# A change to a kernel

A Trainium2 kernel in Tile. Each change is traced through the code before it is run; then its result is given, and at the end why.

## The inputs

From the reference program:

~~~python
D_MODEL = 1024
BATCH = 1
SEQ = 256
DEPTH = 2
GRID_W = 64
CTX_LEN = 256
EPS = 1e-6
ROPE_THETA = 10000.0
A_HEADS = 4
A_DH = 64
A_W = A_HEADS * 2 * A_DH
Q_BLOCK = 128
B_GROUPS = 4
B_GW = 128
B_W = B_GROUPS * B_GW
POOL_WINDOWS = (2, 4, 8, 16)
C_HEADS = 8
C_DH = 64
C_W = C_HEADS * C_DH
NA_ROWS = 8
NA_COLS = 16
D_GROUPS = 4
D_GW = 128
D_W = D_GROUPS * D_GW
CHUNK = 128
N_BRANCH = 4
FFN_HIDDEN = ((8 * D_MODEL // 3 + 255) // 256) * 256
OFF_AQ = 0
OFF_AK = OFF_AQ + A_W
OFF_AV = OFF_AK + A_W
OFF_B = OFF_AV + A_W
OFF_CQ = OFF_B + B_W
OFF_CK = OFF_CQ + C_W
OFF_CV = OFF_CK + C_W
OFF_DU = OFF_CV + C_W
OFF_DV = OFF_DU + D_W
OFF_G = OFF_DV + D_W
IN_COLS = OFF_G + N_BRANCH * D_MODEL
BRANCH_WIDTHS = (A_W, B_W, C_W, D_W)
MIX_W = A_W + B_W + C_W + D_W
kernel_name = 'hybrid_gated_branch_diffusion_block'
_drawn_inputs = setup_inputs
def setup_inputs(seed: int = 0) -> dict:
    key = jax.random.key(seed)
    ks = jax.random.split(key, 24)
    f32 = jnp.float32
    D = D_MODEL
    L = DEPTH
    def nrm(k, shape, scale):
        return jax.random.normal(k, shape, f32) * scale
    return {
        'x': nrm(ks[0], (BATCH, SEQ, D), 1.0),
        'c': nrm(ks[1], (BATCH, D), 1.0),
        'ctx': nrm(ks[2], (BATCH, CTX_LEN, D), 1.0),
        'c_ctx': nrm(ks[3], (D,), 1.0),
        'w_mod': nrm(ks[4], (L, D, 6 * D), 0.5 * D ** -0.5),
        'b_mod': nrm(ks[5], (L, 6 * D), 0.02),
        'norm1_g': 1.0 + nrm(ks[6], (L, D), 0.02),
        'w_in': nrm(ks[7], (L, D, IN_COLS), D ** -0.5),
        'a_qk_g': 1.0 + nrm(ks[8], (L, 2, A_DH), 0.02),
        'a_lambda': nrm(ks[9], (L, 4, A_DH), 0.1),
        'a_subln_g': 1.0 + nrm(ks[10], (L, 2 * A_DH), 0.02),
        'b_pool_w': nrm(ks[11], (L, B_GROUPS, B_GW, B_GW), B_GW ** -0.5),
        'b_pool_s': 1.0 + nrm(ks[12], (L, B_W), 0.1),
        'c_qk_g': 1.0 + nrm(ks[13], (L, 2, C_DH), 0.02),
        'c_rpb': nrm(ks[14], (L, C_HEADS, 2 * NA_ROWS - 1, 2 * NA_COLS - 1), 0.5),
        'd_vn_g': 1.0 + nrm(ks[15], (L, D_W), 0.02),
        'd_ws': nrm(ks[16], (L, D_GROUPS, CHUNK, CHUNK), CHUNK ** -0.5),
        'd_bs': 1.0 + nrm(ks[17], (L, D_GROUPS, CHUNK), 0.02),
        'w_branch': nrm(ks[18], (L, MIX_W, D), A_W ** -0.5),
        'w_out': nrm(ks[19], (L, D, D), D ** -0.5),
        'norm2_g': 1.0 + nrm(ks[20], (L, D), 0.02),
        'w_gu': nrm(ks[21], (L, D, 2 * FFN_HIDDEN), D ** -0.5),
        'w_down': nrm(ks[22], (L, FFN_HIDDEN, D), FFN_HIDDEN ** -0.5),
    }
def setup_inputs(seed=0):
    import zlib
    import numpy as np
    out = dict(_drawn_inputs(seed))
    spreads = {}
    factors = {'norm1_g': 5.513,
     'a_qk_g': 8.0,
     'a_lambda': 8.0,
     'a_subln_g': 64.0,
     'b_pool_s': 2.809,
     'c_qk_g': 8.0,
     'c_rpb': 8.0,
     'd_vn_g': 8.0,
     'd_bs': 8.0,
     'norm2_g': 7.14}
    for name, (base, spread) in spreads.items():
        noise = np.random.default_rng([zlib.crc32(name.encode()), seed]).standard_normal(out[name].shape)
        drawn = base * np.exp(spread * noise) if base else spread * noise
        out[name] = __import__('jax').numpy.asarray(drawn.astype(out[name].dtype))
    for name, factor in factors.items():
        out[name] = (out[name] * factor).astype(out[name].dtype)
    return out
~~~

## The kernel

This version passes the check below. Parts that the changes do not touch are left out, as marked.

~~~python
import math
from contextlib import ExitStack
from itertools import islice
import numpy as np
import concourse.bass as bass
import concourse.tile as tile
from concourse import mybir
from concourse._compat import with_exitstack
F32 = mybir.dt.float32
F32R = mybir.dt.float32r
I32 = mybir.dt.int32
BF16 = mybir.dt.bfloat16
# ... lines 13 to 17 left out
P = 128
D = 1024
KD = D // P
SEQ = 256
CTX = 256
DEPTH = 2
GRID_W = 64
EPS = 1e-6
HID = 2816
NHT = HID // P
POOL_WINDOWS = (2, 4, 8, 16)
COL_A, COL_B, COL_C, COL_DU, COL_DV, COL_G = 0, 1536, 2048, 3584, 4096, 4608
OFF_AQ, OFF_AK, OFF_AV, OFF_CQ, OFF_CK, OFF_CV, OFF_DV = range(0, 7 * 512, 512)
OFF_B, OFF_DU, OFF_G = 0, 512, 1024
MASKED = -1.0e30
N_SLOT = 13
@with_exitstack
def hybrid_block(ctx: ExitStack, tc: tile.TileContext, t: dict, out: bass.AP):
# ... lines 36 to 38 left out
    wraw = ctx.enter_context(tc.tile_pool(name="wraw", bufs=4))
    wsp = ctx.enter_context(tc.tile_pool(name="wsp", bufs=3))
    slot = ctx.enter_context(tc.tile_pool(name="slot", bufs=N_SLOT))
    tmp = ctx.enter_context(tc.tile_pool(name="tmp", bufs=4))
    atp = ctx.enter_context(tc.tile_pool(name="atp", bufs=6))
    ptp = ctx.enter_context(tc.tile_pool(name="ptp", bufs=4))
    stk = ctx.enter_context(tc.tile_pool(name="stk", bufs=1))
# ... lines 46 to 57 left out
    def quad(name, shape):
        return ptp.tile(shape, F32, tag="q", name=name)
# ... lines 60 to 62 left out
        return atp.tile([P, 512], F32, tag="at", name=name)
    def new_slot(name, dt=F32):
        return slot.tile([P, 4, 512], dt, tag="S", name=name)
# ... lines 66 to 68 left out
    def new_pair(name, n_tok):
        if n_tok > SEQ:
            return new_slot(name + "_hi", F32R), new_slot(name + "_lo", F32R)
        both = slot.tile([P, 2, 4, SEQ], F32R, tag="S", name=name)
# ... lines 73 to 75 left out
    def weave(main, *fillers):
        owed = [0.0] * len(fillers)
        for _ in main:
            for n, (f, rate) in enumerate(fillers):
                owed[n] += rate
                while owed[n] >= 1.0:
                    owed[n] -= 1.0
                    if next(f, 0) is None:
                        continue
                    owed[n] = -1.0e9
    def drain(f):
        for _ in f:
            pass
    deferred = []
    def defer(f, wait):
        deferred.append([wait, f])
# ... lines 92 to 102 left out
    def lo_of(o, full, hi):
        return nc.vector.tensor_tensor(o, full, hi.bitcast(F32), op=ALU.subtract)
# ... lines 105 to 132 left out
        h = smb.tile([P, 32], F32, tag="nh", name="nr_h")[:, :n]
# ... lines 134 to 137 left out
        for _ in range(3):
# ... lines 139 to 150 left out
                wf = wraw.tile([P, 1024], F32, tag="wraw", name="w_mod")
# ... lines 152 to 165 left out
    def first_load(part):
        ws = []
        for k0 in range(0, KD, 4):
            w = slot.tile([P, 2, 4, 256], F32, tag="S", name="w_mod0")
            for v in range(2):
                nc.sync.dma_start(w[:, v], t["w_mod"][k0 // 4, 4 * v + part])
            ws.append(w)
        return ws
    def first_conditioning(part, ws):
        ps = aux("ps_mod")
        for k in range(KD):
            for v in range(2):
                j = 64 * v + 32 * (k % 2)
                mm(ps[j:j + 32, :256], csil[:, k, :], ws[k // 4][:, v, k % 4, :], k < 2, k >= KD - 2)
# ... lines 180 to 185 left out
        k0 = 2 * part
        for s in range(2):
            nc.vector.tensor_tensor(mcol[0][:, 0:2, s, k0:k0 + 2], view[:, s], bcol[0][:, 0:2, k0:k0 + 2], op=ALU.add)
    def gate_row(l, vec, s):
        g = quad("gate_row", [P, 2, 512])
        r = mscr[l, vec // 3, s * D:(s + 1) * D].rearrange("(o h n) -> o h n", o=1, h=2)
        nc.sync.dma_start(g, r.to_broadcast([P, 2, 512]))
        return g
    def split_weights(src, into=None):
        _, nk, nc_ = src.shape
        raw = wraw.tile([P, 1024], F32, tag="wraw", name="w_raw")
        rv = raw[:, :nk * nc_].rearrange("p (k n) -> p k n", k=nk)
        nc.sync.dma_start(rv, src)
        if into is None:
            hi = wsp.tile([P, 1024], F32R, tag="whi", name="w_hi")
            lo = wsp.tile([P, 1024], F32R, tag="wlo", name="w_lo")
            hv = hi[:, :nk * nc_].rearrange("p (k n) -> p k n", k=nk)
            lv = lo[:, :nk * nc_].rearrange("p (k n) -> p k n", k=nk)
        else:
            hv, lv = into
# ... lines 206 to 217 stand in the diff
            k0, hv, lv = held[order[n]]
            for i in group:
                for k in range(2):
                    ah, al = act(k0 + k, i)
                    mm(banks[i], ah, hv[:, k, :], n == 0 and k == 0, False)
                    mm(banks[i], ah, lv[:, k, :], False, False)
                    mm(banks[i], al, hv[:, k, :], False, n == n_k // 2 - 1 and k == 1)
                if n == n_k // 2 - 1:
                    consume(i, banks[i])
        up = list(range(n_k // 2))
        late = up[-2:] if pairs else []
        for n in up:
            into = kept() if first is not None and given is None and n < n_k // 2 - 2 else None
            hv, lv = split_weights(w[n, col // 512], into) if given is None else given[n]
            held.append((2 * n, hv, lv))
            flush(len(groups[0]) // 2)
            if n not in late:
                products(n, groups[0], up)
            yield
        for i in groups[0] if late else []:
            for n in late:
                products(n, [i], up)
            yield
        for group in groups[1:]:
            for n in up:
                flush(len(group) // 2)
                products(n, group, up[::-1] if not ahead else up)
                yield
    def by_token_wide(w, col, act, n_k, tiles, consume):
        banks = {i: bank(f"pw{i}") for i in tiles}
        for n in range(n_k // 2):
            c0 = col // 256
            raw = wraw.tile([P, 1024], F32, tag="wraw", name="w_raw")
            nc.sync.dma_start(raw.rearrange("p (c k n) -> p c k n", c=2, k=2),
                              w[n // 2, c0:c0 + 2, :, n % 2 * 2:n % 2 * 2 + 2].rearrange("c p k n -> p c k n"))
            hi = wsp.tile([P, 1024], F32R, tag="whi", name="w_hi")
            lo = wsp.tile([P, 1024], F32R, tag="wlo", name="w_lo")
            nc.scalar.copy(hi, raw)
            lo_of(lo, raw, hi)
            hv, lv = (x.rearrange("p (c k n) -> p c k n", c=2, k=2) for x in (hi, lo))
# ... lines 258 to 269 left out
    def split_pair(w, cols, n, kept=False, later=False):
# ... lines 271 to 274 left out
    def split_pair_now(w, cols, n, kept, later):
        raw = wraw.tile([P, 1024], F32, tag="wraw", name="w_raw")
# ... lines 277 to 279 left out
        if kept:
            both = slot.tile([P, 2, 1024], F32R, tag="S", name="keep")
            hi, lo = both[:, 0], both[:, 1]
        else:
            hi = wsp.tile([P, 1024], F32R, tag="whi", name="w_hi")
            lo = wsp.tile([P, 1024], F32R, tag="wlo", name="w_lo")
# ... lines 286 to 291 left out
    def by_token_pair(w, cols, act, n_k, tiles, consume, first=None, given=()):
        groups = [tiles] if first is None else [first, [i for i in tiles if i not in first]]
        banks = {i: bank(f"pg{i}") for i in tiles}
        held = []
        def products(n, group, begin, end):
            hv, lv = held[n]
            for i in group:
                o = banks[i].rearrange("p (c n) -> p c n", c=2)
                for k in range(2):
                    ah, al = act(2 * n + k, i)
                    mm(o, ah, hv[:, :, k, :], begin and k == 0, False)
                    mm(o, ah, lv[:, :, k, :], False, False)
                    latest[0] = mm(o, al, hv[:, :, k, :], False, end and k == 1).ins
                if end:
                    consume(i, banks[i])
        up = list(range(n_k // 2))
        for n in up:
            if n < len(given):
                held.append(given[n])
            else:
                held.append(split_pair(w, cols, n))
            flush(1)
            products(n, groups[0], n == 0, n == up[-1])
            yield
        for group in groups[1:]:
            for n in up:
                flush(1)
                products(n, group, n == 0, n == up[-1])
                yield
    def by_feature(w, col, act, n_k, n_tok, consume):
        ps = [bank(f"pf{j}")[:, :n_tok] for j in range(2)]
        for k0 in range(0, n_k, 4):
            hv, lv = split_weights(w[k0 // 4, col // 256])
            flush(2 if n_tok > SEQ else 1)
            for j in range(2):
                feature_products(ps[j], hv, lv, act, k0, n_k, j, 0, n_tok)
# ... lines 328 to 330 left out
    def feature_products(o, hv, lv, act, k0, n_k, j, a, b, begin=None, end=None):
        c = slice(j * P, (j + 1) * P)
        begin = k0 == 0 if begin is None else begin
        end = k0 + 4 == n_k if end is None else end
        for k in range(4):
            ah, al = act(k0 + k)
# ... lines 337 to 352 stand in the diff
                    feature_products(banks[n][j], hv, lv, act, k0, 8, j, SEQ, n_tok)
                yield
        for n, k0, hv, lv in held[::-1]:
            flush(2 if n_tok > SEQ else 1)
            for j in range(2):
                feature_products(banks[n][j], hv, lv, act, k0, 8, j, 0, SEQ, k0 == 4, k0 == 0)
            if n == 0 and k0 == 0:
                for m, (_, _, consume) in enumerate(cols):
                    for j in range(2):
                        consume(j, banks[m][j])
            yield
    def modulated(l, g_name, v_shift, v_scale, res):
        gcol = small("gcol", KD)
        nc.sync.dma_start(gcol, t[g_name][l])
        hs, ls = [], []
        n, ms, a = {}, {}, {}
        def squares(s, i, hf):
            if hf == 0:
                ms[s, i] = asmall("ms", 2)
# ... lines 372 to 383 stand in the diff
                ls.extend(new_slot(f"h_lo{i}", F32R) for i in range(2))
            if s not in a:
                a[s] = asmall("mod_a", KD)
            ka, kb = ks[0], ks[-1] + 1
            nc.vector.scalar_tensor_tensor(a[s][:, ka:kb], mcol[l][:, v_scale, s, ka:kb], 1.0, gcol[:, ka:kb], op0=ALU.add, op1=ALU.mult)
            for k0 in ks[::2]:
                pt = aux("ps_nT")
                for u in range(2):
                    for i in range(2):
                        nc.tensor.transpose(pt[:, u * 256 + i * P:u * 256 + (i + 1) * P], n[s, i][:, (k0 + u) * P:(k0 + u + 1) * P], ident)
                full = work("h_full")
                for u in range(2):
                    nc.scalar.activation(full[:, u * 256:(u + 1) * 256], pt[:, u * 256:(u + 1) * 256], AF.Identity,
                                         bias=mcol[l][:, v_shift, s, k0 + u:k0 + u + 1], scale=a[s][:, k0 + u:k0 + u + 1])
                fv = full.rearrange("p (u n) -> p u n", u=2)
                hd = hs[k0 // 4][:, k0 % 4:k0 % 4 + 2, s * 256:(s + 1) * 256]
                ld = ls[k0 // 4][:, k0 % 4:k0 % 4 + 2, s * 256:(s + 1) * 256]
                nc.scalar.copy(hd, fv)
                lo_of(ld, fv, hd)
        def put_tile(s, i, ks):
# ... lines 404 to 406 left out
            if s not in a:
                a[s] = asmall("mod_a", KD)
                nc.vector.scalar_tensor_tensor(a[s], mcol[l][:, v_scale, s], 1.0, gcol, op0=ALU.add, op1=ALU.mult)
            pts = [aux("ps_nT")[:, :2 * P] for _ in range(2)]
            full = work("h_full")
            t0 = s * 256 + i * P
            hd = hs[ks[0] // 4][:, :, t0:t0 + P]
            part = lambda u: (full[:, u * P:(u + 1) * P], pts[u // 2][:, u % 2 * P:(u % 2 + 1) * P],
                              a[s][:, ks[u]:ks[u] + 1], mcol[l][:, v_shift, s, ks[u]:ks[u] + 1])
            def turn():
                for u in range(4):
                    nc.tensor.transpose(part(u)[1], n[s, i][:, ks[u] * P:(ks[u] + 1) * P], ident)
# ... lines 419 to 423 left out
                for u in range(2, 4):
                    o, x, scale, shift = part(u)
                    nc.vector.scalar_tensor_tensor(o, x, scale, shift.to_broadcast([P, P]), op0=ALU.mult, op1=ALU.add)
            fv = full.rearrange("p (u n) -> p u n", u=4)
# ... lines 428 to 433 stand in the diff
    def moving_of(hs, ls, n_tok):
        return lambda k: (hs[k // 4][:, k % 4, :n_tok], ls[k // 4][:, k % 4, :n_tok])
    def qk_consumer(name, qk, op, row, which=None, wait=2, groups=((0, 1, 2, 3),)):
        ready = {}
        def consume(i, ps):
            group = [g for g in groups if i in g][0]
            n = awork("qn")
            nc.scalar.copy(n, ps)
            sq = work("sq")
            nc.scalar.activation(sq, ps, AF.Square, scale=0.125)
            if group not in ready:
                ready[group] = smb.tile([P, 32], F32, tag="ms", name="hms"), smb.tile([P, 32], F32, tag="rs", name="hrs"), []
            ms, rs_all, scales = ready[group]
            j = 8 * group.index(i)
            nc.vector.tensor_reduce(ms[:, j:j + 8], sq.rearrange("p (g d) -> p g d", g=8), axis=AX.X, op=ALU.add)
            rs = rs_all[:, j:j + 8]
            def scale():
                n3 = n.rearrange("p (g d) -> p g d", g=8)
                nc.vector.tensor_tensor(n3, n3, rs.unsqueeze(2).to_broadcast([P, 8, 64]), op=ALU.mult)
                if which is not None and i < 2:
                    cg, sg = op["rope", which]
                    w = work("qw")
                    for b in range(2):
                        sgb = sg[:, i, :].rearrange("p (a b e) -> p a b e", a=2, b=2)[:, :, b, :]
                        w4 = w.rearrange("p (g a b e) -> p g a b e", g=8, a=2, b=2)[:, :, :, b, :]
                        n4 = n.rearrange("p (g a b e) -> p g a b e", g=8, a=2, b=2)[:, :, :, 1 - b, :]
                        nc.vector.tensor_tensor(w4, n4, sgb.unsqueeze(1).to_broadcast([P, 8, 2, 16]), op=ALU.mult)
                    nc.vector.tensor_tensor(n3, n3, cg[:, i:i + 1, :].to_broadcast([P, 8, 64]), op=ALU.mult)
                    nc.vector.tensor_tensor(n, n, w, op=ALU.add)
                defer(flip, wait)
            def flip():
                if name not in qk:
                    qk[name] = new_slot(name)
                pt = aux("ps_qT")
                for f in range(4):
                    nc.tensor.transpose(pt[:, f * P:(f + 1) * P], n[:, f * P:(f + 1) * P], ident)
                o = qk[name][:, :, i * P:(i + 1) * P]
                if which is not None and i < 2:
                    nc.scalar.copy(o, pt.rearrange("p (f n) -> p f n", f=4))
                else:
                    nc.scalar.activation(o, pt.rearrange("p (f n) -> p f n", f=4), AF.Copy, scale=op["gqc"][:, row:row + 1])
            scales.append(scale)
            if len(scales) == len(group):
                rsqrt_rows(rs_all[:, :8 * len(group)], ms[:, :8 * len(group)])
                for f in scales:
                    defer(f, wait)
        return consume
# ... lines 481 to 486 left out
    def stacked(qT, kT, hp, n_q):
        qs = stk.tile([P, 2, 512], F32R, tag="qs", name="q_stack")[:, :, :n_q]
        ks = stk.tile([P, 2, 512], F32R, tag="ks", name="k_stack")
# ... lines 490 to 498 left out
    def score(o, parts, c, qt, k0, n_key):
        qs, ks, ql = parts
# ... lines 501 to 503 left out
    def diff_attention(qT, kT, v, tiles, y_hi, y_lo, nlam, gsub):
        nt = len(tiles)
        st = {}
        def keys(qt):
            return (0, 4) if qt < 2 else (2, 2)
        def scores(h, qt):
            k0, nk = keys(qt)
# ... lines 511 to 530 left out
        def flip(h, qt):
            nk = keys(qt)[1]
# ... lines 533 to 539 left out
        def values(h, qt):
            k0, nk = keys(qt)
# ... lines 542 to 549 left out
        def finish(h):
# ... lines 551 to 555 left out
            rs = asmall("u_rs", nt)
# ... lines 557 to 561 left out
        def put(h):
            u = st.pop(("y", h))
            pt = aux("ps_yT")[:, :nt * P]
            for qt in range(nt):
                nc.tensor.transpose(pt[:, qt * P:(qt + 1) * P], u[:, qt * P:(qt + 1) * P], ident)
            hd = y_hi[:, h, :nt * P]
            nc.scalar.activation(hd, pt, AF.Copy, scale=gsub)
            nc.vector.scalar_tensor_tensor(y_lo[:, h, :nt * P], pt, gsub, hd.bitcast(F32), op0=ALU.mult, op1=ALU.subtract)
# ... lines 570 to 572 left out
        end = (nt - 1)
# ... lines 574 to 588 left out
    def head_attention(l, qT, kT, v, tiles, y_hi, y_lo):
        st = {}
        def keys(qt):
            return (0, 4) if qt < 2 else (2, 2)
        def scores(h, qt):
            hp = h // 2
            k0, nk = keys(qt)
# ... lines 596 to 610 left out
        def flip(h, qt):
            nk = keys(qt)[1]
# ... lines 613 to 619 left out
        def values(hp, s):
            k0, nk = keys(2 * s)
            pts = [st.pop(("pT", 2 * hp + c, s)) for c in range(2)]
            po = aux("ps_co")[:, :256]
            for k in range(nk):
                for c in range(2):
                    h = 2 * hp + c
                    mm(po[64 * c:64 * c + 64, :], v[:, k0 + k, h * 64:(h + 1) * 64], pts[c][:, k, :], k == 0, k == nk - 1)
            hd = y_hi[:, hp, s * 256:s * 256 + 256]
            nc.scalar.copy(hd, po)
            lo_of(y_lo[:, hp, s * 256:s * 256 + 256], po, hd)
        def stack(hp):
            b = quad("bias", [P, 2, 6, 64])
# ... lines 633 to 635 left out
            st["bias"] = b
            st["parts"] = stacked(qT, kT, hp, len(tiles) * P)
        units = []
        for hp in range(4):
            units.append(("stack", hp))
            for s in range(len(tiles) // 2):
# ... lines 642 to 653 left out
    def load_res(src, name):
        r = slot.tile([P, 2, D], F32, tag="S", name=name)
        nc.sync.dma_start(r, src.rearrange("(i p) d -> p i d", p=P))
        return r
    xscr = dscr.tile([SEQ, D], F32, name="xscr")
    later = []
    def cond_steps():
        while later:
            yield from conditioning(*later[0])
# ... lines 663 to 668 stand in the diff
    for l in range(DEPTH):
        last = l == DEPTH - 1
        lam_init = 0.8 - 0.6 * math.exp(-0.3 * l)
        n_tok = SEQ if last else SEQ + CTX
        tiles = [0, 1] if last else [0, 1, 2, 3]
        streams = [0] if last else [0, 1]
        w_in, w_inf = t["w_in"][l], t["w_inf"][l]
        op = {}
        def small_operands():
# ... lines 678 to 691 left out
            turn = quad("turn", [P, 2, 2, 2, 64])
# ... lines 693 to 697 left out
        if l == 0:
            res = [load_res(t["x"], "res_x"), load_res(t["ctx"], "res_c")]
# ... lines 700 to 702 left out
            hs, ls, squares, norm, put = modulated(l, "norm1_g", 0, 1, res)
            for s in range(2):
                for i in range(2):
                    squares(s, i, 0)
                    squares(s, i, 1)
                    norm(s, i)
            def quarters():
                loaded = [first_load(0), first_load(1)]
                for part in range(4):
                    if part in (1, 2):
                        loaded.append(first_load(part + 1))
                    first_conditioning(part, loaded[part])
                    for s in range(2):
                        put(s, range(2 * part, 2 * part + 2))
# ... lines 717 to 719 left out
                        small_operands()
                    yield
            begin = quarters()
            next(begin)
        else:
# ... lines 725 to 731 stand in the diff
        def merge_by_token(n, br, yh, yl):
            if n == 0:
                acc.append(slot.tile([P, 2, D], F32, tag="S", name="acc"))
            if n == 3:
                for i in range(2):
                    h, lo = new_pair(f"ac{i}", n_tok)
                    ac_hi.append(h)
                    ac_lo.append(lo)
            for half_ in range(2):
                cols = slice(half_ * 512, half_ * 512 + 512)
# ... lines 742 to 745 left out
                yield from by_token_wide(w_inf, OFF_G + br * D + half_ * 512, st, KD, tiles, gate)
                def merge(i, ps):
                    a = acc[0][:, i, cols]
# ... lines 749 to 753 left out
                yield from by_token_wide(t["w_branch"][l, br:br + 1], half_ * 512,
                                         lambda k, i: (yh[:, k, i * P:(i + 1) * P], yl[:, k, i * P:(i + 1) * P]), 4, tiles, merge)
# ... lines 756 to 768 left out
        def merge_branch(n, br, yh, yl):
            if last:
# ... lines 771 to 774 left out
            if n == 3:
                for i in range(2):
                    h, lo = new_pair(f"ac{i}", n_tok)
                    ac_hi.append(h)
                    ac_lo.append(lo)
            for d0 in range(0, KD, 2):
# ... lines 781 to 784 left out
                yield from by_feature(w_inf, OFF_G + br * D + d0 * P, mv, KD, n_tok, gate)
# ... lines 786 to 797 left out
                yield from by_feature(t["w_branch"][l, br:br + 1], d0 * P,
                                      lambda k: (yh[:, k, :n_tok], yl[:, k, :n_tok]), 4, n_tok, merge)
        qk = {}
        wait = 2
        def mixing():
# ... lines 803 to 806 left out
            lpr = work("lpr")[:, :128].rearrange("p (a d) -> p a d", a=2)
            av4 = al.rearrange("p (a b) d -> p a b d", a=2)
            nc.vector.tensor_tensor(lpr, av4[:, :, 0, :], av4[:, :, 1, :], op=ALU.mult)
            nc.vector.tensor_reduce(lp, lpr, axis=AX.X, op=ALU.add)
            nc.scalar.activation(lp, lp, AF.Exp)
# ... lines 812 to 818 stand in the diff
                if n:
                    mixing()
                yield from part
        weave(a_proj(), (begin, 1.0 if l == 0 else 1.3))
        ya_hi, ya_lo = new_pair("ya", n_tok)
        def a_attn():
            while deferred:
                yield
            yield from diff_attention(qk["aq"], qk["ak"], qk["av"], tiles, ya_hi, ya_lo, op["nlam"], op["gsub"])
        def d_branch():
            vD = new_slot("vD")
            mix = quad("mix", [P, 2, 4, P])
# ... lines 831 to 833 left out
            def dv_consumer(i, ps):
# ... lines 835 to 837 left out
                rs = small("drs", 1)
                rsqrt_eps(rs, ms)
                nc.vector.tensor_scalar_mul(vD[:, i, :], ps, rs)
            yield from by_token(w_in, OFF_DV, st, KD, tiles, dv_consumer)
            yd_hi, yd_lo = new_pair("yd", n_tok)
            for g0 in (0, 2):
                uD = quad("uD", [P, 2, 512])
                yield from by_feature(w_inf, OFF_DU + g0 * P, mv, KD, n_tok,
                                      lambda j, ps: nc.scalar.copy(uD[:, j, :n_tok], ps))
                for g in (g0, g0 + 1):
                    ps = aux("ps_sv")[:, :n_tok]
                    for i in tiles:
                        mm(ps[:, i * P:(i + 1) * P], vD[:, i, g * P:(g + 1) * P], wst[:, g, :], True, True)
                    y = work("yd")[:, :n_tok]
                    nt = len(tiles)
# ... lines 853 to 855 left out
                    nc.scalar.copy(yd_hi[:, g, :n_tok], y)
# ... lines 857 to 863 left out
        def c_proj():
            yield from by_token(w_in, OFF_CQ, st, KD, tiles, qk_consumer("cq", qk, op, 4, None, wait, (tuple(tiles),)))
            yield from by_token(w_in, OFF_CK, st, KD, [0, 1, 2, 3], qk_consumer("ck", qk, op, 5, None, wait))
            yield from by_token(w_in, OFF_CV, st, KD, [0, 1, 2, 3], keep_consumer("cv", qk))
        weave(c_proj(), (f, 0.6 if last else 1.5))
        drain(f)
# ... lines 870 to 875 left out
        def b_products():
            yb.extend(new_pair("yb", n_tok))
            held = slot.tile([P, 4, SEQ + P], F32, tag="S", name="pool_c")
# ... lines 879 to 884 left out
                    bufs = slot.tile([P, 3, 2, SEQ + 16], F32, tag="S", name="pool")
# ... lines 886 to 903 left out
            def project(pair):
                yb_hi, yb_lo = yb[:2]
                both = aux("ps_pw") if ns == 1 else None
                for g in pair:
                    ps = aux("ps_pw") if ns > 1 else both[:, g % 2 * SEQ:g % 2 * SEQ + SEQ]
# ... lines 909 to 911 left out
            for g0 in (2, 0):
                cs = [window(g0), window(g0 + 1)]
                yield from by_feature(w_inf, OFF_B + g0 * P, mv, KD, n_tok, lambda j, ps: cs[j](j, ps))
            yb.append(project)
        def b_merge():
            for n, pair in enumerate(((2, 3), (0, 1))):
                defer(lambda pair=pair: yb[2](pair), n + 1)
            yield from merge_branch(2, 1, yb[0], yb[1])
        f = c_attn()
        if last:
            weave(b_products(), (f, 0.9))
            weave(merge_branch(1, 0, ya_hi, ya_lo), (f, 0.9))
            weave(b_merge(), (f, 0.9))
        else:
            weave(merge_branch(1, 0, ya_hi, ya_lo), (f, 2.0))
            drain(f)
            weave(b_products(), (cond, 0.85))
            weave(b_merge(), (cond, 0.85))
        drain(f)
        weave(merge_branch(3, 2, yc_hi, yc_lo), (cond, 0.85))
# ... lines 932 to 956 stand in the diff
                def consume(i, ps):
                    s, ii = i // 2, i % 2
                    y = work("rs_y")
                    nc.vector.tensor_tensor(y, ps, rows[s][:, nh, :], op=ALU.mult)
                    rr = res[s][:, ii, nh * 512:(nh + 1) * 512]
                    nc.vector.tensor_tensor(rr, rr, y, op=ALU.add)
                    if not final:
                        return
                    if nxt is None:
                        nc.sync.dma_start(out[i * P:(i + 1) * P, nh * 512:(nh + 1) * 512], rr)
                    else:
                        nxt[2](s, ii, nh)
                return consume
# ... lines 970 to 979 stand in the diff
                first_pairs.append(both)
                for _ in range(4):
                    next(products)
                low()
                norm(0, 0)
                for _ in range(3):
                    next(products)
                a, b = (put.tile(0, 0, range(k0, k0 + 4)) for k0 in (0, 4))
                a[0](), b[0]()
                a[1](), a[2](), a[3](), b[1](), b[2](), b[3](), a[4]()
                next(products)
                b[4]()
                norm(0, 1)
                first_pairs.append(split_pair(t["w_gu"][l], (0, NHT // 2), 3))
                drain(products)
                for _ in range(3):
                    next(g)
                a, b = (put.tile(0, 1, range(k0, k0 + 4)) for k0 in (0, 4))
                a[0](), b[0]()
                a[1](), a[2](), a[3](), b[1](), b[2](), a[4]()
                behind.extend([b[3]().ins, b[4]().ins])
                for _ in range(5):
                    next(g)
        if l == 0:
# ... lines 1004 to 1022 stand in the diff
                hid = []
                def act_h(k, i):
                    x = hid[k // 4]
                    return x[:, k % 4, 0, i * P:(i + 1) * P], x[:, k % 4, 1, i * P:(i + 1) * P]
                for h0 in range(p0, p1, 2):
                    if (h0 - p0) % 4 == 0:
                        hid.append(slot.tile([P, 4, 2, n_tok], F32R, tag="S", name="hid"))
                    prods = {}
                    def gated(i, ps):
                        sl = work("silu")[:, :256]
                        nc.scalar.activation(sl, ps[:, :256], AF.Silu)
                        if not prods:
                            prods["both"] = awork("prod")
                        p_ = prods["both"][:, i * 256:i * 256 + 256]
                        nc.vector.tensor_tensor(p_, sl, ps[:, 256:], op=ALU.mult)
                    def turn(prods=prods, x=hid[-1], j=(h0 - p0) % 4):
                        pt = aux("ps_hT")
                        pr = prods["both"]
# ... lines 1041 to 1044 left out
                        hd = x[:, j:j + 2, 0, :]
                        nc.scalar.copy(hd, pv)
                        lo_of(x[:, j:j + 2, 1, :], pv, hd)
                    yield from by_token_pair(t["w_gu"][l], (h0 // 2, NHT // 2 + h0 // 2), st2, KD, tiles, gated,
                                             [0] if h0 == 0 else None, first_pairs if h0 == 0 else ())
# ... lines 1050 to 1056 stand in the diff
                def act_h(k, i):
                    x = hid[k // per]
                    return x[:, k % per, 0, i * P:(i + 1) * P], x[:, k % per, 1, i * P:(i + 1) * P]
                for h0 in range(p0, p1, 2):
                    sl = {}
                    if (h0 - p0) % per == 0:
                        hid.append(slot.tile([P, per, 2, n_tok], F32R, tag="S", name="hid"))
                    def act(j, ps):
                        sl[j] = work("silu")[:, :n_tok]
                        nc.scalar.activation(sl[j], ps, AF.Silu)
                    def prod(j, ps):
                        h = h0 - p0 + j
                        nc.vector.tensor_tensor(sl[j], sl[j], ps, op=ALU.mult)
                        hd = hid[h // per][:, h % per, 0, :]
                        nc.scalar.copy(hd, sl[j])
# ... lines 1072 to 1105 stand in the diff
    nf = 16
    inv = (f(10000.0) ** (-np.arange(nf, dtype=f) / f(nf))).astype(f)
    ar = (tok // GRID_W).astype(f)[:, None] * inv
    ac = (tok % GRID_W).astype(f)[:, None] * inv
    ang = np.concatenate([ar, ar, ac, ac], axis=-1).astype(f)
# ... lines 1111 to 1115 left out
    col = np.arange(GRID_W)
    w0 = np.clip(col - 8, 0, GRID_W - 16)
    ok = (col[None, :] >= w0[:, None]) & (col[None, :] < w0[:, None] + 16)
# ... lines 1119 to 1125 left out
def _laid_out(i):
    a = {k: np.asarray(v) for k, v in i.items()}
    f = np.float32
    col8 = lambda v: v.reshape(DEPTH, KD, P).transpose(0, 2, 1)
    col4 = lambda v: v.reshape(DEPTH, 4, P).transpose(0, 2, 1)
    cc = np.stack([a["c"][0], a["c_ctx"]], axis=-1).reshape(KD, P, 2).transpose(1, 0, 2)
    swap = lambda v: v.reshape(DEPTH, 2, 2, 16)[:, :, ::-1].reshape(DEPTH, 64)
    aqk, cqk = a["a_qk_g"], a["c_qk_g"]
    qk = np.stack([aqk[:, 0], swap(aqk[:, 0]), aqk[:, 1], swap(aqk[:, 1]), cqk[:, 0], cqk[:, 1]], axis=1)
    col = np.arange(GRID_W)
    dc = np.clip(col[None, :] - col[:, None] + 15, 0, 30)
# ... lines 1137 to 1139 left out
    def pieces(w, nk, nc_):
        m, k, n = w.shape
        return w.reshape(m, k // (nk * P), nk, P, n // nc_, nc_).transpose(0, 1, 4, 3, 2, 5)
    by_token = lambda w: pieces(w, 2, 512)
    by_feature = lambda w: pieces(w, 4, 256)
    w_in = a["w_in"]
# ... lines 1146 to 1170 left out
~~~

## The check

Each version is built for the chip and then run in the instruction-level simulator with its race detector on. The run must end, and the outputs must be finite and agree with the reference within bounds. A version can fail by a data race, a semaphore race, a deadlock, NaN or inf, wrong values, a read of memory that it has not written, or a refusal by the build. The simulator fills memory that was never written with NaN and refuses most reads of bytes that still belong to an earlier tile. Tile gives a tile its slot at its first write; tiles of one tag take their slots in the order in which the code first writes them, while other ready work may be reordered; a deadlock over slots is found when the kernel is built.

## Change 1, to the kernel above

~~~diff
--- before.py
+++ after.py
@@ -206,12 +206,21 @@
         nc.scalar.copy(hv, rv)
         lo_of(lv, rv, hv)
         return hv, lv
+    def split_steps(src, into=None):
+        _, nk, nc_ = src.shape
+        raw = wraw.tile([P, 1024], F32, tag="wraw", name="w_raw")
+        rv = raw.rearrange("p (k n) -> p k n", k=nk)
+        nc.sync.dma_start(rv, src)
+        if into is None:
+            into = wsp.tile([P, 1024], F32R, tag="whi", name="w_hi"), wsp.tile([P, 1024], F32R, tag="wlo", name="w_lo")
+        hv, lv = (x.rearrange("p (k n) -> p k n", k=nk) for x in into)
+        return (hv, lv), lambda: nc.scalar.copy(hv, rv), lambda: lo_of(lv, rv, hv)
     behind = []
     def kept():
         both = slot.tile([P, 2, 2, 512], F32R, tag="S", name="keep")
         return both[:, 0], both[:, 1]
     def by_token(w, col, act, n_k, tiles, consume, first=None, ahead=False, pairs=False, given=None):
-        groups = [tiles] if first is None else [first, [i for i in tiles if i not in first]]
+        groups = [tiles] if first is None else first if isinstance(first[0], list) else [first, [i for i in tiles if i not in first]]
         banks = {i: bank(f"pt{i}") for i in tiles}
         held = []
         def products(n, group, order):
@@ -337,16 +346,12 @@
             mm(o[:, a:b], hv[:, k, c], ah[:, a:b], begin and k == 0, False)
             mm(o[:, a:b], hv[:, k, c], al[:, a:b], False, False)
             mm(o[:, a:b], lv[:, k, c], ah[:, a:b], False, end and k == 3)
-    def by_feature_pair(cols, act, n_tok):
+    def by_feature_pair(cols, act, n_tok, given):
         banks = [[bank(f"pf{j}")[:, :n_tok] for j in range(2)] for _ in cols]
         held = []
         for n, (w, col, _) in enumerate(cols):
             for k0 in (0, 4):
-                into = None
-                if n == 0:
-                    kept = slot.tile([P, 2, 4, 256], F32R, tag="S", name="keep")
-                    into = kept[:, 0], kept[:, 1]
-                hv, lv = split_weights(w[k0 // 4, col // 256], into)
+                hv, lv = given[len(held)]
                 held.append((n, k0, hv, lv))
                 flush(2 if n_tok > SEQ else 1)
                 for j in range(2):
@@ -372,12 +377,16 @@
             c = slice(hf * 512, hf * 512 + 512)
             nc.scalar.activation(work("n_sq"), res[s][:, i, c], AF.Square, scale=1.0 / math.sqrt(D), accum_out=ms[s, i][:, hf:hf + 1])
         def norm(s, i):
+            norm_of(s, i)()
+        def norm_of(s, i):
             m = ms[s, i]
             rs = asmall("rs", 1)
             nc.vector.scalar_tensor_tensor(rs, m[:, 0:1], EPS, m[:, 1:2], op0=ALU.add, op1=ALU.add)
             nc.gpsimd.tensor_tensor(rs, rs, half[:, :1], op=ALU.pow)
-            n[s, i] = quad("n_tok", [P, D])
-            nc.vector.tensor_scalar_mul(n[s, i], res[s][:, i, :], rs)
+            def norm_apply():
+                n[s, i] = quad("n_tok", [P, D])
+                nc.vector.tensor_scalar_mul(n[s, i], res[s][:, i, :], rs)
+            return norm_apply
         def put(s, ks):
             if not hs:
                 hs.extend(new_slot(f"h_hi{i}", F32R) for i in range(2))
@@ -428,6 +437,7 @@
             return (turn, scalar_half, vector_half, lambda: nc.scalar.copy(hd, fv),
                     lambda: lo_of(ls[ks[0] // 4][:, :, t0:t0 + P], fv, hd))
         put.tile = put_tile
+        norm.of = norm_of
         return hs, ls, squares, norm, put
     def stationary_of(hs, ls):
         return lambda k, i: (hs[k // 4][:, k % 4, i * P:(i + 1) * P], ls[k // 4][:, k % 4, i * P:(i + 1) * P])
@@ -663,6 +673,7 @@
             done.add(later.pop(0))
     cond = cond_steps()
     done = set()
+    ak_done, ak_products = [], []
     def need(l, gi):
         while (l, gi) not in done:
             next(cond)
@@ -725,7 +736,7 @@
             small_operands()
             hs, ls = begin_next
             nc.sync.dma_start(xscr.rearrange("(i p) d -> p i d", p=P), res[0])
-            begin = put_x
+            begin = iter(())
         st = stationary_of(hs, ls)
         mv = moving_of(hs, ls, n_tok)
         acc, ac_hi, ac_lo = [], [], []
@@ -812,7 +823,12 @@
             nc.vector.tensor_tensor(nlam, lp[:, 1:2], lp[:, 0:1], op=ALU.subtract)
             nc.vector.tensor_scalar(nlam, nlam, 1.0, -lam_init, op0=ALU.mult, op1=ALU.add)
         def a_proj():
-            yield from by_token(w_in, OFF_AK, st, KD, [0, 1, 2, 3], qk_consumer("ak", qk, op, 2, 1, wait, ((2, 3), (0, 1)) if last else ((0, 1, 2, 3),)), None if l == 0 else [2, 3], True)
+            keys_done = qk_consumer("ak", qk, op, 2, 1, wait, ((2, 3), (0, 1)) if last else ((0, 1, 2, 3),))
+            if last:
+                ak_done.append(keys_done)
+                yield from ak_products[0]
+            else:
+                yield from by_token(w_in, OFF_AK, st, KD, [0, 1, 2, 3], keys_done)
             queries = by_token(w_in, OFF_AQ, st, KD, tiles, qk_consumer("aq", qk, op, 0, 0, wait, (tuple(tiles),)))
             values = by_token(w_in, OFF_AV, st, KD, [0, 1, 2, 3], keep_consumer("av", qk))
             for n, part in enumerate((values, queries) if last else (queries, values)):
@@ -932,25 +948,59 @@
         res = [load_res(t["x"] if l == 0 else xscr, "res_x")]
         if not last:
             res.append(load_res(t["ctx"], "res_c"))
-        def boundary(nxt):
-            _, _, squares, norm, put = nxt
-            def ctx_steps():
-                for _ in range(3):
-                    yield
-                for i in range(2):
-                    norm(1, i)
-                for k0 in range(0, KD, 2):
-                    yield
-                    put(1, range(k0, k0 + 2))
-                yield
-            def x_steps():
-                for i in range(2):
-                    norm(0, i)
-                yield
-                for k0 in range(0, KD, 2):
-                    put(0, range(k0, k0 + 2))
-                    yield
-            return ctx_steps(), x_steps()
+        def stream_by_stream(products, nxt, g, srcs, given):
+            norm, put = nxt[3].of, nxt[4].tile
+            ks = range(0, 4), range(4, 8)
+            def split(n):
+                both, hi, lo = split_steps(srcs[n], split_slot() if n == 0 else None)
+                given.append(both)
+                return hi, lo
+            def split_slot():
+                both = slot.tile([P, 2, 1024], F32R, tag="S", name="keep")
+                return both[:, 0], both[:, 1]
+            with tc.manual_schedule(engines={mybir.EngineType.PE, mybir.EngineType.DVE, mybir.EngineType.Activation}):
+                hi0, lo0 = split(0)
+                hi0()
+                for _ in range(4):
+                    next(products)
+                lo0()
+                hi1, lo1 = split(1)
+                hi1()
+                norm(1, 0)()
+                for _ in range(4):
+                    next(products)
+                lo1()
+                apply = norm(1, 1)
+                a, b = (put(1, 0, k) for k in ks)
+                a[0](), b[0]()
+                a[1](), a[3](), b[1](), b[3]()
+                a[2](), apply(), a[4](), b[2](), b[4]()
+                for _ in range(4):
+                    next(products)
+                a, b = (put(1, 1, k) for k in ks)
+                a[0](), b[0]()
+                next(products)
+                hi2, lo2 = split(2)
+                apply = norm(0, 0)
+                a[1](), a[3](), b[1](), b[3](), hi2()
+                a[2](), apply(), a[4](), b[2]()
+                next(products)
+                hi3, lo3 = split(3)
+                for _ in range(2):
+                    next(products)
+                b[4](), lo2()
+                apply = norm(0, 1)
+                a, b = (put(0, 0, k) for k in ks)
+                a[0](), b[0]()
+                next(g)
+                a[1](), a[3](), hi3(), b[1](), b[3]()
+                a[2](), apply(), lo3(), a[4](), b[2](), b[4]()
+                next(g)
+                a, b = (put(0, 1, k) for k in ks)
+                a[0](), b[0]()
+                a[1](), b[1](), a[3](), b[3]()
+                a[2](), b[2](), a[4](), b[4]()
+                next(g)
         def residual(vec, nxt):
             rows = {s: gate_row(l, vec, s) for s in streams}
             def consumer(nh, final):
@@ -970,10 +1020,9 @@
             return consumer
         if l == 0:
             need(0, 1)
-        by_stream = None if last else [2, 3]
+        by_stream = [[2], [3], [0], [1]]
         nxt = modulated(l, "norm2_g", 3, 4, res)
         cons = residual(2, nxt)
-        ctx_steps, x_steps = boundary(nxt)
         def tile_by_tile(products, g, first_pairs, norm, put):
             with tc.manual_schedule(engines={mybir.EngineType.PE, mybir.EngineType.DVE, mybir.EngineType.Activation}):
                 both, low = split_pair(t["w_gu"][l], (0, NHT // 2), 2, True, True)
@@ -1004,19 +1053,15 @@
             need(0, 2)
         act_o = stationary_of(ac_hi, ac_lo)
         weave(by_token(t["w_out"][l], 0, act_o, KD, tiles, cons(0, True)))
+        last_parts = [split_weights(t["w_out"][l, n, 1], kept() if n < 2 else None) for n in range(4)]
+        last_products = by_token(t["w_out"][l], 512, act_o, KD, tiles, cons(1, True), [0] if last else by_stream, given=last_parts)
         if last:
-            last_parts = [split_weights(t["w_out"][l, n, 1], kept() if n < 2 else None) for n in range(4)]
-            last_products = by_token(t["w_out"][l], 512, act_o, KD, tiles, cons(1, True), [0], given=last_parts)
             first_pairs = [split_pair(t["w_gu"][l], (0, NHT // 2), n, True) for n in range(2)]
-            norm_put = nxt[3:]
-        else:
-            weave(by_token(t["w_out"][l], 512, act_o, KD, tiles, cons(1, True), by_stream), (ctx_steps, 1.0))
-            drain(ctx_steps)
+        norm2 = nxt
         hs2, ls2 = nxt[:2]
         mv2 = moving_of(hs2, ls2, n_tok)
         nxt = None if last else modulated(l + 1, "norm1_g", 0, 1, res)
         cons = residual(5, nxt)
-        ctx_next, x_next = boundary(nxt) if not last else (None, None)
         def swiglu_by_token(first_pairs):
             st2 = stationary_of(hs2, ls2)
             for p0, p1 in ((0, 14), (14, NHT)):
@@ -1050,7 +1095,7 @@
                     defer(lambda turn=turn: in_order(latest[0], turn), 2)
                 for nh in range(2):
                     yield from by_token(t["w_down"][l, p0 // 2:p1 // 2], nh * 512, act_h, p1 - p0, tiles, cons(nh, p1 == NHT))
-        def swiglu():
+        def swiglu(given, ends):
             for p0, p1 in ((0, 14), (14, NHT)):
                 per = 2 if n_tok > SEQ else 4
                 hid = []
@@ -1072,34 +1117,33 @@
                         lo_of(hid[h // per][:, h % per, 1, :], sl[j], hd)
                     cols = [(t["w_gu"][l], h0 * P, act), (t["w_gu"][l], HID + h0 * P, prod)]
                     if h0 == 0 and not last:
-                        yield from by_feature_pair(cols, mv2, n_tok)
+                        yield from by_feature_pair(cols, mv2, n_tok, given)
                     else:
                         for w, col, consume in cols:
                             yield from by_feature(w, col, mv2, KD, n_tok, consume)
                 for nh in range(2):
                     end = p1 == NHT
-                    if end and nh and not last:
-                        need(1, 0)
-                        at_end[0] = True
-                    yield from by_token(t["w_down"][l, p0 // 2:p1 // 2], nh * 512, act_h, p1 - p0, tiles,
-                                        cons(nh, end), by_stream if nh and end else None)
-        at_end = [False]
-        def ctx_late():
-            while not at_end[0]:
-                yield
-            yield from ctx_next
+                    if end and nh:
+                        parts = [split_weights(t["w_down"][l, p0 // 2 + n, 1], kept() if n < 2 else None) for n in range(4)]
+                        ends.append(by_token(t["w_down"][l, p0 // 2:p1 // 2], 512, act_h, p1 - p0, tiles, cons(1, True), by_stream, given=parts))
+                        return
+                    yield from by_token(t["w_down"][l, p0 // 2:p1 // 2], nh * 512, act_h, p1 - p0, tiles, cons(nh, end))
         if last:
             g = swiglu_by_token(first_pairs)
-            tile_by_tile(last_products, g, first_pairs, *norm_put)
+            tile_by_tile(last_products, g, first_pairs, *norm2[3:])
             drain(g)
         else:
-            late = ctx_late()
-            g = swiglu()
-            weave(islice(g, 8), (x_steps, 1.5))
-            weave(g, (cond, 0.85), (late, 1.0))
-            drain(late)
+            given, ends = [], []
+            g = swiglu(given, ends)
+            w_gu = t["w_gu"][l]
+            stream_by_stream(last_products, norm2, g, [w_gu[k, c] for c in (0, NHT // 2) for k in (0, 1)], given)
+            weave(g, (cond, 0.85))
+            need(1, 0)
             drain(cond)
-            begin_next, put_x = nxt[:2], x_next
+            parts, w_next = [], t["w_in"][l + 1]
+            ak_products.append(by_token(w_next, OFF_AK, stationary_of(*nxt[:2]), KD, [0, 1, 2, 3], lambda i, ps: ak_done[0](i, ps), [2, 3], True, given=parts))
+            stream_by_stream(ends[0], nxt, ak_products[0], [w_next[n, OFF_AK // 512] for n in range(4)], parts)
+            begin_next = nxt[:2]
 def _shape_constants():
     f = np.float32
     tok = np.arange(SEQ)
~~~

### Trace

1. The hunks, in order.
- `split_steps`: a weight split in three parts (DMA, ACT copy, DVE subtract), tags wraw, whi, wlo. `by_token` accepts a list of groups.
- `by_feature_pair`: takes `given` splits instead of making them.
- `norm`: split into a statistic part and `norm_apply`, which creates and writes a `quad` tile (pool `ptp`, tag "q").
- `put.tile` is joined by `norm.of`; `ak_done` and `ak_products` are new; `begin = iter(())` in layer 1; `a_proj` reads ready products.
- `boundary` is removed and `stream_by_stream` added, under `tc.manual_schedule` for PE, DVE and Activation.
- Layer 0: `last_parts` and `last_products` are made for both layers, and groups become `[[2], [3], [0], [1]]`.
- `swiglu` returns its final product generator in `ends`; the layer tail calls `stream_by_stream` again with next-layer keys.

2. `split_steps`. For w_in the source is [P, 2, 512], and for w_gu [P, 4, 256]. Both hold 1024 elements, so `raw.rearrange(... k=nk)` fits. `both[:, 0]` of [P, 2, 1024] rearranges the same way. Each `lo` call comes after its `hi` call at all four n. Closed.

3. `by_token` trip count. Is the generator long enough for the `next` calls? With four groups of one tile and `late` empty, the first group yields 4 times, and three more groups yield 4 each, 16 in all. The schedule takes 4, 4, 4, 1, 1, 2 = 16. The last consume, at n = 0 of group [1], runs before the sixteenth yield. Closed by that sum.

4. Slots of tag "S" at the first call. `res` takes 2, `ac_hi`/`ac_lo` 4, `kept()` for n = 0, 1 takes 2, `split_slot` 1, and `hs`/`ls` 4 by `new_slot` if the omitted lines of `put_tile` match `put`. The total is 13, and `N_SLOT` is 13. It fits without a spare.

5. Tag whi, bufs=3. Parts 2 and 3 of `last_parts` hold two, and split(1) takes the third. `hi2()` needs a fourth. Group [1] runs `up[::-1]`, so the first `next` there uses part 3 for the last time, and `hi2()` follows it. `hi3()` comes after all products, with part 2 finished as well. The order lets each slot come free first.

6. Tag "q", bufs=4. `ptp` has 4 buffers and `quad` gives every tile the same tag. Which tiles are live at the first `norm(1, 0)()` in layer 0?
- `cons = residual(2, nxt)` executes `rows = {s: gate_row(l, vec, s) for s in streams}` at once. `streams` is [0, 1], so there are two quads, each written by a DMA. Count 2.
- `last_products` captures `cons(1, True)` of this residual. Its `consume` reads `rows[s]` in `nc.vector.tensor_tensor(y, ps, rows[s][:, nh, :], op=ALU.mult)`. Row 1 is needed until tile 3, row 0 until tile 1.
- The unchanged line `cons = residual(5, nxt)` then executes, still before `stream_by_stream(last_products, ...)`. It makes two more quads and issues their DMAs. Count 4.
- Inside `stream_by_stream`, four `next(products)` run group [2], which reads row 1 but leaves tile 3 to read it. Then `norm(1, 0)()` calls `norm_apply`, whose `quad("n_tok", [P, D])` is first written by `nc.vector.tensor_scalar_mul`. This is a fifth tile.

7. Can any of the four be released before that write? Row 1 of vec 2 is last read by `consume(3)`, a Vector instruction reached by the next four `next(products)`, after `norm(1, 0)()` in the code. Row 0 of vec 2 is last read by `consume(1)`, later still. The vec 5 rows are read only by the `w_down` consumers, much later. Could the vec 5 row DMAs be held back so that n_tok gets a slot? Tiles of one tag are first written in code order, so n_tok stands behind both. Could the scheduler move `consume(3)` ahead of the n_tok write? The block is `tc.manual_schedule` with DVE among its engines, so the written Vector order stands: the n_tok write waits for a slot that only a later Vector instruction frees. The cycle closes.

8. Was this count different before? Formerly the second half of w_out was woven with `ctx_steps` before `residual(5, nxt)` ran: two rows and two ctx n_tok tiles, exactly 4. The x norms came after the vec 2 rows were finished. In layer 1 `streams` is [0], so one row per residual plus two n_tok tiles is again 4. The new layer 0 path alone has 2 + 2 + 1. At the second `stream_by_stream` only the vec 5 rows are live, so two n_tok tiles fit there.

9. Order inside `put_tile`. Its tuple is (turn, scalar_half, vector_half, copy of `fv` to `hd`, lo_of). The new block runs `a[1](), a[3](), b[1](), b[3]()` and only then `a[2]()`. Does index 3 read all of `full`? `fv` is the whole `full`, and the printed loop `for u in range(2, 4)` of the vector half writes columns 256 to 511. So the copy reads those columns before this tile has them, and dependencies follow the traced order. `tile_by_tile` runs `a[1](), a[2](), a[3]()`. The columns are unwritten in that tile or belong to an earlier one: a second fault, visible only in a run.

10. `ak_products`. `lambda i, ps: ak_done[0](i, ps)` is resolved at consume time. The second `stream_by_stream` takes three `next(g)`, with group [2, 3] consuming only at n = 3, the fourth; `a_proj` appends `ak_done` before continuing. `given=parts` holds entries 0 to 2 by then, and the fourth is there too. Closed by the append before `yield from ak_products[0]`.

11. Weighing. The slot cycle on tag "q" in layer 0 holds on every schedule that keeps the manual Vector order, and is found while the kernel is built. The early read of `full` would be met only in simulation. The forecast is therefore a deadlock over slots, with the unwritten read as the fault behind it.

Verdict before the run: it deadlocks (chance of passing: 3 in 100).

### Result

The version deadlocked.

~~~text
DeadlockException: Deadlock detected!
Tile n_tok_5327 (needed by I-5328, InstTensorScalarPtr from kernel.py::388) is waiting for a slot of tag 'q' of pool 'ptp' (bufs=4); all of that tag's slots are held by gate_row_5099, gate_row_5101, gate_row_5275, gate_row_5277.
Tile w_mod_5712 (needed by I-5713, InstDMACopy from kernel.py::152) is waiting for a slot of tag 'wraw' of pool 'wraw' (bufs=4); all of that tag's slots are held by w_mod_5682, w_raw_5319, w_raw_5445, w_raw_5472.
If the tiles on a line above must be live at the same time, raise bufs= for their tag or give some of them another tag.
  line 1212, in kernel: build(nc, arrays)
  line 1205, in build: with tile.TileContext(nc) as tc:
~~~

## Trying a fix

Steps 6 and 7 found this: `gate_row_5099` and `gate_row_5101` are the vec 2 rows, `gate_row_5275` and `gate_row_5277` the vec 5 rows, and `n_tok_5327` is the fifth tile of tag 'q'. The vec 5 rows must follow the first `stream_by_stream`. Step 9's early copies need mending too.

~~~diff
--- before.py
+++ after.py
@@ -974,6 +974,6 @@
                 a, b = (put(1, 0, k) for k in ks)
                 a[0](), b[0]()
-                a[1](), a[3](), b[1](), b[3]()
-                a[2](), apply(), a[4](), b[2](), b[4]()
+                a[1](), a[2](), apply(), a[3](), a[4]()
+                b[1](), b[2](), b[3](), b[4]()
                 for _ in range(4):
                     next(products)
@@ -983,6 +983,6 @@
                 hi2, lo2 = split(2)
                 apply = norm(0, 0)
-                a[1](), a[3](), b[1](), b[3](), hi2()
-                a[2](), apply(), a[4](), b[2]()
+                a[1](), a[2](), apply(), a[3](), a[4]()
+                b[1](), b[2](), b[3](), hi2()
                 next(products)
                 hi3, lo3 = split(3)
@@ -994,11 +994,11 @@
                 a[0](), b[0]()
                 next(g)
-                a[1](), a[3](), hi3(), b[1](), b[3]()
-                a[2](), apply(), lo3(), a[4](), b[2](), b[4]()
+                a[1](), a[2](), apply(), a[3](), hi3(), lo3(), a[4]()
+                b[1](), b[2](), b[3](), b[4]()
                 next(g)
                 a, b = (put(0, 1, k) for k in ks)
                 a[0](), b[0]()
-                a[1](), b[1](), a[3](), b[3]()
-                a[2](), b[2](), a[4](), b[4]()
+                a[1](), b[1](), a[2](), b[2]()
+                a[3](), b[3](), a[4](), b[4]()
                 next(g)
         def residual(vec, nxt):
@@ -1062,5 +1062,6 @@
         mv2 = moving_of(hs2, ls2, n_tok)
         nxt = None if last else modulated(l + 1, "norm1_g", 0, 1, res)
-        cons = residual(5, nxt)
+        if last:
+            cons = residual(5, nxt)
         def swiglu_by_token(first_pairs):
             st2 = stationary_of(hs2, ls2)
@@ -1138,4 +1139,5 @@
             w_gu = t["w_gu"][l]
             stream_by_stream(last_products, norm2, g, [w_gu[k, c] for c in (0, NHT // 2) for k in (0, 1)], given)
+            cons = residual(5, nxt)
             weave(g, (cond, 0.85))
             need(1, 0)
~~~

Two vec 2 rows and two `n_tok` tiles make four, and each later `n_tok` follows the transposes of an older one. The three `next(g)` calls reach no `cons`, so the late assignment is safe. Every copy of `fv` now follows both halves, with each engine's written order unchanged. The exactly full tag "S" and the left-out lines of `put_tile`, `flush` and the PSUM pools remain risks, but the counts favour a pass. Chance of passing: 77 in 100.

The patched version passed the check.

The run confirms that the patched version builds and agrees with the reference, though it was not run on a chip. The patch cures the fault and gives up only the early fetch of layer 0's vec 5 rows. "must follow" is too strong: as the message offers, more `bufs` or another tag for some of these tiles could also serve, if SBUF has the room. No run tested the reordered copies alone, so those hunks are not proven. That `scalar_half` runs on Activation rests on left-out lines.

## Why change 1 failed

The rule that decides is the stated Tile rule: a tile takes its slot at its first write, in code order within a tag. `tc.manual_schedule` with DVE then keeps the Vector reads that would release a vec 2 row behind the write that waits. The count comes from the code and the message. The message's second line, on tag 'wraw', is no separate fault: the patch leaves that tag's tiles as they are and passes.

Before the change, the whole second half of w_out, with its reads of the vec 2 rows, stood in the code before `residual(5, nxt)` wrote its rows.

On a chip. The build stops while the instructions are being ordered, so no program exists and nothing reaches a chip.

The trace in hindsight. The verdict was right, and steps 6 and 7 decided it. The result settles step 7's doubt whether `consume(3)` could be moved ahead of n_tok.

Step 3 has one false detail: "at n = 0 of group [1]". The code consumes when `n == n_k // 2 - 1`, so n = 3, where `held[order[n]]` is piece 0; the sum of 16 stands. Step 4 rests partly on left-out lines of `put_tile`.

Step 8 counts too high for the old code. `ctx_steps` reached `norm(1, i)` only after group [2, 3] had been consumed, so row 1 was finished, and row 0 plus two n_tok tiles made 3, not "exactly 4". In layer 1 likewise the vec 2 row is finished, by `drain(products)` at the latest, before the second tile is turned, and tile (0, 0) is already turned when `norm(0, 1)` runs. Step 8's conclusion, that only the new layer 0 path exceeds 4, stands.

Step 9's second fault stands in the printed order, but it was never run, because the build stopped first. The patched version does not have it: there each `a[2]()` and `b[2]()` precedes its copy.

To carry over. When a change turns a finished product loop into a generator run later under `tc.manual_schedule`, list which tiles its consumers still hold, add those made at once by the next setup call, and compare that with `bufs` at each new tile's first write.
